# Hybrid SSD, short-convolution, Fourier and windowed attention block with gated FFN

A Trainium2 kernel in Tile, and a series of changes to it. Each change is traced through the code, then its result is given.

The kernel normalises the input, transposes and modulates it into `hT`, and feeds projections for short convolution, SSD, gates, an FFN, a Fourier branch and three attention passes. Most projections split each fp32 operand into a high and a low `float32r` part, and `mm3` adds three matmuls per product in PSUM. At the start, `ada_sum` forms per-partition partial sums on VectorE, `lanes` sums them over partitions with matmuls against `ones`, and `mod_k` and `h_k` apply the resulting scale and bias. PSUM tiles come from the pool `pp` with four `"mm"`, two `"aux"` and two `"tr"` slots, six of which `pss` holds through the first projection. Tile derives the waits from tile accesses, and `manual_schedule` covers VectorE and ScalarE in the opening block.

## The inputs

The reference program's inputs, by name, type and shape:

~~~text
x: float32 [1, 512, 1024]
c: float32 [1, 1024]
ada_w: float32 [1, 1024, 6144]
ada_b: float32 [1, 6144]
mix_pre_g: float32 [1, 1024]
mix_post_g: float32 [1, 1024]
w_in: float32 [1, 1024, 10272]
ssd_conv_w: float32 [1, 4, 3072]
ssd_conv_b: float32 [1, 3072]
ssd_dt_bias: float32 [1, 32]
ssd_a_log: float32 [1, 32]
ssd_d: float32 [1, 32]
ssd_norm_g: float32 [1, 2048]
w_ssd_out: float32 [1, 2048, 1024]
sc_conv_w: float32 [1, 3, 1024]
w_sc_out: float32 [1, 1024, 1024]
w_o: float32 [1, 1024, 1024]
ffn_pre_g: float32 [1, 1024]
ffn_post_g: float32 [1, 1024]
w_up: float32 [1, 1024, 5632]
ffn_conv_w: float32 [1, 3, 5632]
ffn_conv_b: float32 [1, 5632]
w_down: float32 [1, 2816, 1024]
norm_w_2: float32 [1024]
w_in_2: float32 [1024, 6144]
q_norm_w_2: float32 [24, 64]
k_norm_w_2: float32 [24, 64]
w_fourier_2: float32 [8, 64, 64]
w_out_2: float32 [1024, 1024]
~~~

## The kernel

This version passes the check below. Parts that the changes do not touch are left out, as marked.

~~~python
from contextlib import ExitStack
import concourse.bass as bass
import concourse.tile as tile
from concourse import mybir
from concourse._compat import with_exitstack
F32 = mybir.dt.float32
F32R = mybir.dt.float32r
I32 = mybir.dt.int32
AF = mybir.ActivationFunctionType
ALU = mybir.AluOpType
AX = mybir.AxisListType
S = 512
D = 1024
EPS = 1e-6
DI = 2048
NH = 32
DFF = 2816
KFF = DFF // 128
O_XBC = 2048
O_DT = 5120
O_SC = 5152
O_GT = 8224
@with_exitstack
def hybrid_fourier_attention_kernel(ctx: ExitStack, tc: tile.TileContext, A: dict, out: bass.AP):
# ... lines 25 to 28 left out
    cst = ctx.enter_context(tc.tile_pool(name="cst", bufs=1))
    wp = ctx.enter_context(tc.tile_pool(name="wp", bufs=2))
    hp = ctx.enter_context(tc.tile_pool(name="hp", bufs=1))
    pp = ctx.enter_context(tc.tile_pool(name="pp", bufs=2, space=bass.MemoryType.PSUM))
    sp = ctx.enter_context(tc.tile_pool(name="sp", bufs=4))
    def psum(tag):
        return pp.tile([128, 512], F32, tag=tag, bufs=4 if tag == "mm" else 2, name=tag)
    def mm(ps, l, r, start, stop):
        nc.tensor.matmul(ps, l, r, start=start, stop=stop)
    def mm3(ps, a, b, start=True, stop=True):
        mm(ps, a[0], b[0], start, False)
        mm(ps, a[0], b[1], False, False)
        mm(ps, a[1], b[0], False, stop)
    def act(o, i, f=AF.Copy, **kw):
        return nc.scalar.activation(out=o, in_=i, func=f, **kw)
    def tt(o, a, b, op):
        return nc.vector.tensor_tensor(out=o, in0=a, in1=b, op=op)
    def ts(o, a, s1, op0, s2=None, op1=None):
        if op1 is None:
            nc.vector.tensor_scalar(out=o, in0=a, scalar1=s1, scalar2=None, op0=op0)
        else:
            nc.vector.tensor_scalar(out=o, in0=a, scalar1=s1, scalar2=s2, op0=op0, op1=op1)
    def stt(o, a, s, b, op0, op1):
        nc.vector.scalar_tensor_tensor(out=o, in0=a, scalar=s, in1=b, op0=op0, op1=op1)
    MUL, ADD, SUB = ALU.mult, ALU.add, ALU.subtract
    ALL = slice(None)
    def split(src, h, l, scale=None):
        if scale is None:
            return act(h, src), tt(l, src, h.bitcast(F32), SUB)
        else:
            act(h, src, scale=scale)
            stt(l, src, scale, h.bitcast(F32), MUL, SUB)
    def cut(p, *ix):
        return tuple(t[ix] for t in p)
    def pair(pool, shape, tag, bufs=1):
        return (pool.tile(shape, F32R, tag=tag + "h", name=tag + "h", bufs=bufs),
                pool.tile(shape, F32R, tag=tag + "l", name=tag + "l", bufs=bufs))
    def rsqrt(v, w):
        t = lambda nm, dt=F32: sp.tile([128, w], dt, tag=f"rs_{nm}{w}", name=nm, bufs=1)
        y0 = t("y0", I32)
        ts(y0, v.bitcast(I32), -0.5, MUL, float(0x5F3759DF), ADD)
        y = y0.bitcast(F32)
        for last in (False, True):
            a, z, p = t("a"), t("z"), t("p")
            tt(a, y, y, MUL)
            tt(z, a, v, MUL)
            yn = t("y1" if last else "ym")
            if last:
                ts(p, z, -0.5, MUL, 1.5, ADD)
                tt(yn, p, y, MUL)
            else:
                r = t("r")
                ts(p, z, 0.375, MUL, -1.25, ADD)
                tt(r, p, z, MUL)
                stt(yn, r, 1.875, y, ADD, MUL)
            y = yn
        return y
    def rrms(ss, n, w):
        v = sp.tile([128, w], F32, tag=f"rs_v{w}", name="v", bufs=1)
        ts(v, ss, 1.0 / n, MUL, EPS, ADD)
        return rsqrt(v, w)
    def rrms2(sa, sb):
        t = lambda nm: sp.tile([128, 1], F32, tag=f"rr_{nm}", name=nm)
        v, q, y, z, p, r = (t(n) for n in "vqyzpr")
        if sa is None:
            e = eps
        else:
            e = t("e")
            ts(e, sa, D * EPS, ADD)
        act(q, sb, AF.Sqrt, bias=e)
        tt(v, sb, e, ADD)
        nc.vector.reciprocal(out=y, in_=q)
        stt(z, y, v, y, MUL, MUL)
        ts(p, z, -0.5 * D ** 0.5, MUL, 1.5 * D ** 0.5, ADD)
        tt(r, p, y, MUL)
        return r
    def wraw(w, c0, nc_, k0, nk):
        raw = wp.tile([128, nk, nc_], F32, tag="wr", name="wr")
        nc.sync.dma_start(
            out=raw, in_=w[k0 * 128:(k0 + nk) * 128, c0:c0 + nc_].rearrange("(k p) c -> p k c", p=128))
        return raw
    def wsub(raw):
        sh = [128, raw.shape[1], raw.shape[2]]
        h = wp.tile(sh, F32R, tag="wh", name="wh", bufs=4)
        l = wp.tile(sh, F32R, tag="wl", name="wl", bufs=4)
        split(raw, h, l)
        return (h, l)
    def proj_n(ps, wc, hT, sl=ALL, k0=0):
        nk = wc[0].shape[1]
        for k in range(nk):
            mm3(ps, cut(wc, ALL, k), cut(hT, ALL, k0 + k, sl), k == 0, k == nk - 1)
    def units_n(w, c0, n, hT, fin, k0=0, nk=8, l0=0, tag="mm"):
        box = {}
        per = min(2048 // (nk * 128), n)
        def unit(i):
            if i % per == 0:
                box["raw"] = wraw(w, c0 + i * 128, min(per, n - i) * 128, k0, nk)
            o = (i % per) * 128
            wc = wsub(box["raw"][:, :, o:o + 128])
            ps = psum(tag)
            proj_n(ps, wc, hT, k0=l0)
            fin(i, ps)
        return [lambda i=i: unit(i) for i in range(n)]
    def units_s(w, c0, lhs, fin, first=None, late=None):
        box = {}
        wd = 256 if first else 512
        per = 1024 // wd
        def unit(o, st):
            if st == 0 and o == 0 and first:
                box["w"] = first
            elif st == 0:
                raws = [wraw(w, c0 + o, wd, k0, 2 * per) for k0 in range(0, 8, 2 * per)]
                with after(late):
                    box["w"] = [wsub(r[:, i:i + per]) for r in raws for i in (0, per)]
            ps = psum("mm")
            for k in range(8):
                mm3(ps[:, 0:wd], cut(lhs, ALL, k, slice(st * 128, st * 128 + 128)), cut(box["w"][k // per], ALL, k % per),
                    k == 0, k == 7)
            fin(slice(o, o + wd), st, ps[:, 0:wd])
        return [lambda o=o, st=st: unit(o, st) for o in range(0, 512, wd) for st in range(4)]
    def after(ins):
        stack = ExitStack()
        for i in ins or []:
            stack.enter_context(tc.issue_after(i))
        return stack
    def weave(main, side):
        done = 0
        for i, m in enumerate(main):
            m()
            upto = (i + 1) * len(side) // len(main)
            while done < upto:
                side[done]()
                done += 1
        for f in side[done:]:
            f()
    ident = cst.tile([128, 128], F32, name="ident")
    ones = cst.tile([128, 128], F32, name="ones")
    nc.vector.memset(ones, 1.0)
    eps = cst.tile([128, 1], F32, name="eps")
    nc.vector.memset(eps, D * EPS)
    NCA, NCB, NCC, NCD = 120, 120, 88, 88
    cols = cst.tile([128, NCA + NCB + NCC + NCD], F32, name="cols")
    def v128(ap):
        return ap.rearrange("(t p) -> t p", p=128)
    def load_cols(parts, c0, n):
        st = sp.tile([128, 128], F32, tag="colst", name="colst", bufs=2)
        r = 0
        for ap, cnt in parts:
            nc.sync.dma_start(out=st[r:r + cnt, :], in_=ap)
            r += cnt
        def put():
            ps = psum("tr")
            nc.tensor.transpose(ps[:, 0:n], st[0:n, :], ident[0:n, 0:n])
            nc.vector.tensor_copy(cols[:, c0:c0 + n], ps[:, 0:n])
        return put
    C_MG, C_AB, C_SCW, C_SG, C_QW, C_KW = 0, 8, 56, 80, 96, 108
    C_CW = NCA
    C_CB = C_CW + 96
    C_FW = NCA + NCB
    C_FW2 = NCA + NCB + NCC
    C_FB = C_FW2 + 44
    def col(i, n=1):
        return cols[:, i:i + n]
    hT = (hp.tile([128, 8, S], F32R, tag="hh", name="hh"), hp.tile([128, 8, S], F32R, tag="hl", name="hl"))
    c_col = cst.tile([128, 8], F32, name="c_col")
    sds = ExitStack()
    sd = sds.enter_context(tc.tile_pool(name="sd", bufs=1))
    start = ExitStack()
    s0 = start.enter_context(tc.tile_pool(name="s0", bufs=1))
    crow = s0.tile([8, 128], F32, name="crow")
    xt = [s0.tile([128, D], F32, tag=f"x{st}", name=f"x{st}") for st in range(4)]
    sc_segs = [O_SC + D, O_SC + 2 * D, O_SC]
    raw_a, raw_w = {}, {}
    def load_x(st):
        nc.sync.dma_start(out=xt[st], in_=x_d[st * 128:(st + 1) * 128, :])
    def load_ada(k):
        t = raw_a[k] = s0.tile([128, 8, 256], F32, tag="adar", name="adar", bufs=3)
        for i, c0 in ((0, D), (1, 0)):
            nc.sync.dma_start(
                out=t[:, :, i * 128:(i + 1) * 128],
                in_=ada_w[:, c0 + k * 128:c0 + (k + 1) * 128].rearrange("(k p) c -> p k c", p=128))
    def load_w0(k):
        t = raw_w[k] = s0.tile([128, 768], F32, tag="w0r", name="w0r", bufs=3)
        for i, c0 in enumerate(sc_segs):
            nc.sync.dma_start(out=t[:, i * 256:(i + 1) * 256], in_=w_in[k * 128:(k + 1) * 128, c0:c0 + 256])
    def norm_x(st):
        sq = s0.tile([128, D], F32, tag="sq", name="sq")
        ss = sp.tile([128, 1], F32, tag="ss", name="ss")
        act(sq, xt[st], AF.Square, accum_out=ss)
        return rrms2(None, ss)
    def ada_sum(k):
        accs = [s0.tile([128, 256], F32, tag=f"ada{i}", name=f"acc{i}", bufs=2) for i in range(2)]
        for j in range(8):
            a = accs[j % 2]
            if j < 2:
                ts(a, raw_a[k][:, j, :], c_col[:, j:j + 1], MUL)
            else:
                stt(a, raw_a[k][:, j, :], c_col[:, j:j + 1], a, MUL, ADD)
        tt(accs[0], accs[0], accs[1], ADD)
        return accs[0]
    ab1 = sp.tile([128, 8], F32, tag="ab1", name="ab1", bufs=1)
    pss = [psum("mm") for _ in range(4)] + [psum("aux") for _ in range(2)]
    mod = sp.tile([128, 16], F32, tag="mod", name="mod", bufs=1)
    w0, pts = [], {}
    def split_w0(k):
        wc = pair(s0, [128, 768], "w0", 3)
        act(wc[0], raw_w[k])
        nc.gpsimd.tensor_tensor(out=wc[1], in0=raw_w[k], in1=wc[0].bitcast(F32), op=SUB)
        w0.append(wc)
    def turn_x(k, sts=range(4)):
        if k not in pts:
            pts[k] = psum("tr")
        for st in sts:
            nc.tensor.transpose(pts[k][:, st * 128:(st + 1) * 128], xt[st][:, k * 128:(k + 1) * 128], ident)
    def lanes(acc):
        ps = psum("tr")
        for i in range(2):
            mm(ps[:, i:i + 1], acc[:, i * 128:(i + 1) * 128], ones[:, 0:1], True, True)
        return ps
    def mod_k(k, ps):
        ts(mod[:, 2 * k:2 * k + 1], ps[:, 0:1], ab1[:, k:k + 1], ADD, col(C_MG + k), MUL)
        tt(mod[:, 2 * k + 1:2 * k + 2], ps[:, 1:2], col(C_AB + k), ADD)
    def h_k(k):
        sb = dict(scale=mod[:, 2 * k:2 * k + 1], bias=mod[:, 2 * k + 1:2 * k + 2])
        pt = pts.pop(k)
        act(hT[0][:, k, :], pt, AF.Identity, **sb)
        hf = s0.tile([128, S], F32, tag="hf", name="hf", bufs=2)
        act(hf, pt, AF.Identity, **sb)
        return lambda: tt(hT[1][:, k, :], hf, hT[0][:, k, :].bitcast(F32), SUB)
    with tc.manual_schedule(engines={mybir.EngineType.DVE, mybir.EngineType.Activation}):
        nc.sync.dma_start(out=crow, in_=A["c"].rearrange("o (t p) -> (o t) p", p=128))
# ... lines 260 to 272 left out
        load_w0(1)
        cps = psum("tr")
        nc.tensor.transpose(cps[:, 0:8], crow, ident[0:8, 0:8])
        act(c_col, cps[:, 0:8], AF.Silu)
        r = [norm_x(st) for st in range(2)]
        for st in range(2):
            act(xt[st], xt[st], scale=r[st])
        turn_x(0, (0, 1))
        acc = ada_sum(0)
        put()
        ps = lanes(acc)
        r = [norm_x(st) for st in (2, 3)]
        ts(ab1, col(C_AB + 8, 8), 1.0, ADD)
        mod_k(0, ps)
        for st in (2, 3):
            ts(xt[st][:, 0:256], xt[st][:, 0:256], r[st - 2], MUL)
        turn_x(0, (2, 3))
        split_w0(0)
        low = h_k(0)
        for st in (2, 3):
            act(xt[st][:, 256:], xt[st][:, 256:], scale=r[st - 2])
        acc = ada_sum(1)
        low()
        split_w0(1)
        turn_x(1)
        mod_k(1, lanes(acc))
        h_k(1)()
    def next_k(k):
        load_ada(k)
        load_w0(k)
        split_w0(k)
        turn_x(k)
        mod_k(k, lanes(ada_sum(k)))
        h_k(k)()
    def proj_k(k):
        for i, ps in enumerate(pss):
            mm3(ps, cut(w0[k], ALL, slice(i * 128, i * 128 + 128)), cut(hT, ALL, k), k == 0, k == 7)
    for k in range(8):
        if k < 6:
            next_k(k + 2)
        proj_k(k)
    start.close()
    scs = ExitStack()
    scp = scs.enter_context(tc.tile_pool(name="scp", bufs=2, side="right", reuse_waits="tile"))
# ... lines 317 to 325 left out
    def sc_tile(j, cs, ph, pb):
        t = scp.tile([128, S], F32, tag="sct", name="sct")
        tt(t, ph, cs, MUL)
        a = scp.tile([128, S], F32, tag="sca", name="sca")
        act(a, t, scale=col(C_SCW + 16 + j))
        stt(a[:, 1:], t[:, :S - 1], col(C_SCW + 8 + j), a[:, 1:], MUL, ADD)
        stt(a[:, 2:], t[:, :S - 2], col(C_SCW + j), a[:, 2:], MUL, ADD)
        tt(a, pb, a, MUL)
        split(a, scT[0][:, j, :], scT[1][:, j, :])
    def sc_evac(pc):
        cs = scp.tile([128, S], F32, tag="cs", name="cs", bufs=3)
        act(cs, pc)
        return cs
# ... lines 339 to 343 left out
        def fc(i, ps):
            box["c", i] = sc_evac(ps)
        def fh(i, ps):
            box["h", i] = ps
        def fb(i, ps, jp=jp):
            sc_tile(jp * 2 + i, box["c", i], box["h", i], ps)
# ... lines 350 to 352 left out
    for jp in range(4):
        def fg(i, ps):
            t2 = scp.tile([128, S], F32, tag="cs", name="t2", bufs=3)
            act(t2, ps, AF.Tanh, scale=0.5)
            box["g", i] = t2
        def fy(i, ps, jp=jp):
            ym = scp.tile([128, S], F32, tag="sct", name="ym")
            stt(ym, box["g", i], 1.0, ps, ADD, MUL)
            r0 = (jp * 2 + i) * 128
            nc.sync.dma_start(out=ymix_d[r0:r0 + 128, :], in_=ym)
# ... lines 363 to 365 left out
    adp = adas.enter_context(tc.tile_pool(name="adp", bufs=1, reuse_waits="tile"))
    one_r = adp.tile([128, 1], F32R, name="one_r")
    act(one_r, ones[:, 0:1])
    def ada_row(r, part, half, gain, one):
        c0 = part * D + half * 512
        sl = slice(half * 512, half * 512 + 512)
        acc = adp.tile([128, 512], F32, tag="ada", name="acc1", bufs=2)
        for k0 in (0, 4):
            raw = adp.tile([128, 4, 512], F32, tag="adr", name="adr", bufs=2)
            nc.sync.dma_start(
                out=raw, in_=ada_w[k0 * 128:(k0 + 4) * 128, c0:c0 + 512].rearrange("(k p) c -> p k c", p=128))
            for k in range(4):
                if k0 + k == 0:
                    ts(acc, raw[:, 0, :], c_col[:, 0:1], MUL)
                else:
                    stt(acc, raw[:, k, :], c_col[:, k0 + k:k0 + k + 1], acc, MUL, ADD)
        row = adp.tile([1, 2, 512], F32, tag="row", name="row")
        nc.sync.dma_start(out=row[:, 0, :], in_=A["ada_b"][:, c0:c0 + 512])
# ... lines 384 to 386 left out
        parts = pair(adp, [128, 512], "ads")
        split(acc, *parts)
        for i in range(2):
            mm(ps[0:1, :], one_r, parts[i], i == 0, i == 1)
        tt(row[:, 0, :], ps[0:1, :], row[:, 0, :], ADD)
        if gain is not None:
            stt(row[:, 0, :], row[:, 0, :], 1.0 if one else 0.0, row[:, 1, :], ADD, MUL)
        nc.sync.dma_start(out=mod_d[r:r + 1, sl], in_=row[:, 0, :])
    side = []
    for r, (part, gain, one) in enumerate(
            ((2, A["mix_post_g"], False), (3, None, False), (4, A["ffn_pre_g"], True), (5, A["ffn_post_g"], False))):
        for half in range(2):
            side.append(lambda r=r, part=part, half=half, gain=gain, one=one: ada_row(r, part, half, gain, one))
    triu = sd.tile([128, 128], F32, name="triu")
    dbc = sd.tile([128, NH], F32, name="dbc")
    N1 = lambda nm: sd.tile([128, 128], F32, name=nm)
    dt, acs, dcs, eac, cdk = (N1(n) for n in ("dt", "acs", "dcs", "eac", "cdk"))
    def dt_all(i, pdt):
        dtp = adp
        nc.sync.dma_start(out=triu, in_=A["triu"])
        nc.sync.dma_start(out=dbc, in_=A["ssd_d"].broadcast_to([128, NH]))
        dtb = dtp.tile([32, 1], F32, name="dtb")
        nc.sync.dma_start(out=dtb, in_=A["ssd_dt_bias"].rearrange("o h -> h o"))
        alog = dtp.tile([128, NH], F32, name="alog")
        nc.sync.dma_start(out=alog, in_=A["ssd_a_log"].broadcast_to([128, NH]))
        dtT = dtp.tile([32, S], F32, name="dtT")
        ts(dtT, pdt[0:32, :], dtb, ADD)
        pt = psum("tr")
        for c in range(4):
            nc.tensor.transpose(pt[:, c * 32:(c + 1) * 32], dtT[:, c * 128:(c + 1) * 128], ident[0:32, 0:32])
        ptv = pt[:, 0:128]
        N2 = lambda nm: dtp.tile([128, 128], F32, name=nm)
        rl, nx, e, den, tq, t2, pl, adt, arow, alast = (
            N2(n) for n in ("rl", "nx", "sp_e", "den", "tq", "tq2", "pl", "adt", "arow", "alast"))
        ts(rl, ptv, 0.0, ALU.max)
        ts(nx, ptv, 0.0, ALU.min)
        stt(nx, nx, 2.0, ptv, MUL, SUB)
        act(e, nx, AF.Exp)
        ts(den, e, 2.0, ADD)
        nc.vector.reciprocal(out=den, in_=den)
        tt(tq, e, den, MUL)
        tt(t2, tq, tq, MUL)
        ts(pl, t2, 1.0 / 17, MUL, 1.0 / 15, ADD)
        for n in (13, 11, 9, 7, 5, 3, 1):
            tt(pl, pl, t2, MUL)
            ts(pl, pl, 1.0 / n, ADD)
        tt(pl, pl, tq, MUL)
        stt(dt, pl, 2.0, rl, MUL, ADD)
        ea = dtp.tile([128, NH], F32, name="ea")
        act(ea, alog, AF.Exp)
        v3 = lambda t: t.rearrange("p (c h) -> p c h", c=4)
        tt(v3(adt), v3(dt), ea.unsqueeze(1).to_broadcast([128, 4, NH]), MUL)
        ts(adt, adt, -1.0, MUL)
        pa = psum("tr")
        mm(pa[:, 0:128], triu, adt, True, True)
# ... lines 442 to 459 left out
    accp = acc_s.enter_context(tc.tile_pool(name="accp", bufs=1, side="right", reuse_waits="tile"))
    yacc = accp.tile([128, 8, S], F32, name="yacc")
    ssd = ExitStack()
    s1 = ssd.enter_context(tc.tile_pool(name="s1", bufs=1, reuse_waits="tile"))
    def hb(t, c, g):
        return t[:, c * 32 + g * 8:c * 32 + g * 8 + 8].unsqueeze(2).to_broadcast([128, 8, 64])
    def h8(t):
        return t.rearrange("p (h d) -> p h d", h=8)
    def conv_silu(ps, t, a):
        act(a, ps, AF.Identity, scale=col(C_CW + 72 + t), bias=col(C_CB + t))
        for j in (1, 2, 3):
            stt(a[:, j:], ps[:, :S - j], col(C_CW + (3 - j) * 24 + t), a[:, j:], MUL, ADD)
        act(a, a, AF.Silu)
        return a
    def transposes(src):
        ps = psum("tr")
        for c in range(4):
            nc.tensor.transpose(ps[:, c * 128:(c + 1) * 128], src[:, c * 128:(c + 1) * 128], ident)
        return ps
    G = [dict() for _ in range(4)]
    def xs_units(g):
        def fin(i, ps):
            if i == 0:
                G[g]["xs"] = s1.tile([128, 4, 512], F32, tag="xs", name="xs", bufs=2)
            a = conv_silu(ps, g * 4 + i, s1.tile([128, S], F32, tag="cv", name="cv", bufs=3))
            act(G[g]["xs"][:, :, i * 128:(i + 1) * 128], transposes(a).rearrange("p (c n) -> p c n", c=4))
        return units_n(w_in, O_XBC + g * 512, 4, hT, fin)
    def bc_units(g):
        def fb(i, ps):
            bT = conv_silu(ps, 16 + g, s1.tile([128, S], F32, tag="bT", name="bT", bufs=2))
            G[g]["B"] = bT
            G[g]["Bn"] = pair(s1, [128, S], "Bn")
            split(transposes(bT), *G[g]["Bn"])
        def fc(i, ps):
            G[g]["C"] = conv_silu(ps, 20 + g, s1.tile([128, S], F32, tag="cT", name="cT", bufs=1))
            G[g]["Cp"] = pair(s1, [128, S], "Cp")
            split(G[g]["C"], *G[g]["Cp"])
        return units_n(w_in, O_XBC + DI + g * 128, 1, hT, fb) + units_n(w_in, O_XBC + DI + 512 + g * 128, 1, hT, fc)
    def z_units(g):
        def fin(sl, st, ps):
            z = s1.tile([128, 512], F32, tag="z", name="z", bufs=5)
            act(z, ps, AF.Silu)
            G[g].setdefault("z", []).append(z)
        return units_s(w_in, g * 512, hT, fin)
    def ssd_steps(g):
        q = G[g]
        st_ = {}
        def scores():
            ps = psum("aux")
            for c in range(4):
                sl = slice(c * 128, (c + 1) * 128)
                mm(ps[:, sl], q["B"][:, sl], q["C"][:, sl], True, True)
            q["scm"] = s1.tile([128, 4, 128], F32, tag="scm", name="scm")
            tt(q["scm"], ps.rearrange("p (c l) -> p c l", c=4), triu.unsqueeze(1).to_broadcast([128, 4, 128]), MUL)
            q["ss"] = sp.tile([128, 4], F32, tag="ss4", name="ss4", bufs=2)
        def prep(c):
            m = s1.tile([128, 8, 128], F32, tag="m", name="m", bufs=2)
            r0 = (c * 32 + g * 8) * 128
            nc.sync.dma_start(out=m.rearrange("p h l -> p (h l)"), in_=arow_d[:, r0:r0 + 1024].broadcast_to([128, 1024]))
            for h in range(8):
                ci = c * 32 + g * 8 + h
                ts(m[:, h, :], m[:, h, :], acs[:, ci:ci + 1], SUB, 0.0, ALU.min)
            act(m, m, AF.Exp)
            tt(m, m, q["scm"][:, c, :].unsqueeze(1).to_broadcast([128, 8, 128]), MUL)
            xd = s1.tile([128, 512], F32, tag="xd", name="xd", bufs=2)
            tt(h8(xd), h8(q["xs"][:, c, :]), hb(dt, c, g), MUL)
            st_[c] = m, xd
        def states(c):
            xdd = s1.tile([128, 512], F32, tag="xdd", name="xdd")
# ... lines 529 to 533 left out
            new = s1.tile([128, 512], F32, tag="state", name="state", bufs=2)
# ... lines 535 to 542 left out
        def out_y(c):
# ... lines 544 to 548 left out
            y = s1.tile([128, 512], F32, tag="y", name="y", bufs=2)
            tt(h8(y), h8(q["xs"][:, c, :]), dbc[:, g * 8:g * 8 + 8].unsqueeze(2).to_broadcast([128, 8, 64]), MUL)
            tt(y, yd, y, ADD)
            if c:
                yo = psum("aux")
                mm3(yo, cut(q["Cp"], ALL, slice(c * 128, (c + 1) * 128)), st_["sp"])
                yt = s1.tile([128, 512], F32, tag="yt", name="yt")
                tt(h8(yt), h8(yo), hb(eac, c, g), MUL)
# ... lines 557 to 559 left out
            act(y, z, AF.Square, accum_out=q["ss"][:, c:c + 1])
            st_["state"], st_["sp"] = st_.get("new"), st_.get("np")
        def norm():
            r = rrms(q["ss"], 512, 4)
            for c in range(4):
                ts(q["z"][c], q["z"][c], r[:, c:c + 1], MUL)
            q["yT"] = pair(accp, [128, 4, S], "yT")
        def out_t(i):
            pt = psum("tr")
            for c in range(4):
                nc.tensor.transpose(pt[:, c * 128:(c + 1) * 128], q["z"][c][:, i * 128:(i + 1) * 128], ident)
            split(pt, q["yT"][0][:, i, :], q["yT"][1][:, i, :], col(C_SG + g * 4 + i))
        steps = [scores, lambda: prep(0)]
        for c in range(4):
            if c < 3:
                steps += [lambda c=c: prep(c + 1), lambda c=c: states(c)]
            steps.append(lambda c=c: out_y(c))
        steps.append(norm)
        steps += [lambda i=i: out_t(i) for i in range(4)]
        return steps
    def so_units(g):
        def fin(n, ps):
            if g == 0:
                act(yacc[:, n, :], ps)
            else:
                tt(yacc[:, n, :], ps, yacc[:, n, :], ADD)
        box = {}
        def unit(n):
            if n % 4 == 0:
                box["raw"] = wraw(A["w_ssd_out"][0], n * 128, 512, g * 4, 4)
            if n % 2 == 0:
                o = (n % 4) * 128
                box["w"] = wsub(box["raw"][:, :, o:o + 256])
            ps = psum("mm")
            for k in range(4):
                mm3(ps, cut(box["w"], ALL, k, slice((n % 2) * 128, (n % 2) * 128 + 128)), cut(G[g]["yT"], ALL, k),
                    k == 0, k == 3)
            fin(n, ps)
        return [lambda n=n: unit(n) for n in range(8)]
    def gate_units(n0, nn):
        def fin(n, ps):
            t1 = s1.tile([128, S], F32, tag="cv", name="t1g", bufs=3)
            act(t1, ps, AF.Tanh, scale=0.5)
            nc.sync.dma_start(out=gate_d[(n0 + n) * 128:(n0 + n + 1) * 128, :], in_=t1)
        return units_n(w_in, O_GT + n0 * 128, nn, hT, fin)
# ... lines 605 to 616 left out
    gr = grs.enter_context(tc.tile_pool(name="gr", bufs=1, reuse_waits="tile"))
    def row_tile(pool, ap, nm):
        t = pool.tile([128, D], F32, tag=nm, name=nm, bufs=1)
        nc.sync.dma_start(out=t, in_=ap.broadcast_to([128, D]))
        return t
    mixs = ExitStack()
    mp = mixs.enter_context(tc.tile_pool(name="mp", bufs=2, reuse_waits="tile"))
    gg1 = row_tile(mp, mod_d[0:1, :], "gg1")
    sh2, a2 = (row_tile(mp, mod_d[i:i + 1, :], nm) for i, nm in ((1, "sh2"), (2, "a2")))
    mixT = pair(mp, [128, 8, S], "mixT")
    f1 = [mp.tile([128, 512], F32, tag=f"f{st}", name=f"f{st}", bufs=1) for st in range(4)]
    po = [psum("mm") for _ in range(4)]
    box = {}
    for n in range(8):
# ... lines 631 to 637 left out
        t1 = mp.tile([128, S], F32, tag="t1", name="t1r")
        nc.sync.dma_start(out=t1, in_=gate_d[n * 128:(n + 1) * 128, :])
        ym = mp.tile([128, S], F32, tag="ym", name="ymr")
# ... lines 641 to 645 left out
        tt(yacc[:, n, :], py, yacc[:, n, :], ADD)
        stt(t1, t1, 1.0, yacc[:, n, :], ADD, MUL)
        tt(t1, t1, ym, ADD)
        split(t1, mixT[0][:, n, :], mixT[1][:, n, :], 0.5)
# ... lines 650 to 656 left out
    def new_hT(nm):
        return (hp.tile([128, 8, S], F32R, tag="hh", name=nm + "h"), hp.tile([128, 8, S], F32R, tag="hl", name=nm + "l"))
    def second_half(op, W, k0, lhs, f, part, load, gg, store, a, b, dst, ahead, scratch):
# ... lines 660 to 662 left out
        for st in range(4):
            xr = op.tile([128, D], F32, tag="xr", name="xr", bufs=3)
            load(xr, st)
            xrs.append(xr)
            ss = op.tile([128, 2], F32, tag=f"ss{st}", name=f"ss{st}")
# ... lines 668 to 671 left out
        def go(w, st, k):
            mm3(pss[st], cut(lhs[k], ALL, slice(st * 128, st * 128 + 128)), w, k == 0, k == nk - 1)
# ... lines 674 to 684 left out
        def head(st):
# ... lines 686 to 696 left out
            s3 = sp.tile([128, 2], F32, tag="s3", name="s3")
            xa = op.tile([128, D], F32, tag="xa", name="xa", bufs=2)
            for h, src in ((0, f[st]), (1, t)):
                sl = slice(h * 512, h * 512 + 512)
                stt(xr[:, sl], src, r, xr[:, sl], MUL, ADD)
                act(q, xr[:, sl], AF.Square, accum_out=s3[:, h:h + 1])
                nc.gpsimd.tensor_tensor(out=xa[:, sl], in0=xr[:, sl], in1=a[:, sl], op=MUL)
            store(xr, st)
            return xa, s3
        def tail(st, xa, s3):
            r = rrms2(s3[:, 0:1], s3[:, 1:2])
            sc = slice(st * 128, (st + 1) * 128)
            for h in range(2):
                sl = slice(h * 512, h * 512 + 512)
                if b is None:
                    ts(xa[:, sl], xa[:, sl], r, MUL)
                else:
                    stt(xa[:, sl], xa[:, sl], r, b[:, sl], MUL, ADD)
                pt = psum("tr")
                for k in range(4):
# ... lines 717 to 727 left out
    fw = fws.enter_context(tc.tile_pool(name="fw", bufs=1, side="right", reuse_waits="tile"))
    wcs0 = {}
    w_up, w_down = A["w_up"][0], A["w_down"][0]
    def ffn_ahead():
        for i, c0 in enumerate((0, DFF)):
            raw = wraw(w_up, c0, 256, 0, 8)
            for j in range(2):
                wcs0[i, j] = pair(fw, [128, 8, 128], f"w{i}{j}")
                split(raw[:, :, j * 128:(j + 1) * 128], *wcs0[i, j])
    with tc.tile_pool(name="op1", bufs=1, side="right", reuse_waits="tile") as op:
        ends = second_half(op, A["w_o"][0], 0, [cut(mixT, ALL, k) for k in range(8)], f1, None,
                    lambda t, st: nc.sync.dma_start(out=t, in_=x_d[st * 128:(st + 1) * 128, :]), gg1,
                    lambda t, st: nc.sync.dma_start(out=x1_d[st * 128:(st + 1) * 128, :], in_=t), a2, sh2, h2T, ffn_ahead,
                    lambda i: mp.tile([128, S], F32, tag=("t1", "ym")[i], name="sc"))
    mixs.close()
    ff = ExitStack()
    fp = ff.enter_context(tc.tile_pool(name="fp", bufs=2, reuse_waits="tile"))
    part = [[fp.tile([128, 512], F32, tag=f"pt{st}{h}", name=f"pt{st}{h}", bufs=1) for st in range(4)] for h in range(2)]
    def conv3(ps, t, nm):
        a = fp.tile([128, S], F32, tag=nm, name=nm)
        act(a, ps, AF.Identity, scale=col(C_FW2 + t), bias=col(C_FB + t))
        stt(a[:, 1:], ps[:, :S - 1], col(C_FW + 44 + t), a[:, 1:], MUL, ADD)
        stt(a[:, 2:], ps[:, :S - 2], col(C_FW + t), a[:, 2:], MUL, ADD)
        return a
    def perm(t):
        return t.rearrange("p (i a b) -> p b a i", a=4, b=4)
    def bai(t):
        return t.rearrange("p (b a i) -> p b a i", a=4, b=4)
# ... lines 756 to 758 left out
    KA = 12
    def ffn_pair(n, pg, pv):
        ga = conv3(pg, n, "ga")
        act(ga, ga, AF.Silu)
        va = conv3(pv, KFF + n, "va")
        tt(ga, ga, va, MUL)
        f = pair(fp, [128, S], "fT", KA)
        act(bai(f[0]), perm(ga))
        tt(bai(f[1]), perm(ga), bai(f[0].bitcast(F32)), SUB)
        fT.append(f)
# ... lines 769 to 820 left out
    def load_x1(t, b):
        v = x1_d.rearrange("(i a b) d -> b a i d", a=4, b=4)
        nc.sync.dma_start(out=t, in_=v[b])
    qws = ExitStack()
    qw = qws.enter_context(tc.tile_pool(name="qw", bufs=1, side="right", reuse_waits="tile"))
    wq0 = []
    def q_ahead():
        raw = wraw(A["w_in_2"], 1024, 256, 0, 8)
        for j in range(2):
            wq0.append(pair(qw, [128, 4, 256], f"wq{j}"))
            split(raw[:, j * 4:j * 4 + 4], *wq0[j])
    with tc.tile_pool(name="op2", bufs=1, side="right", reuse_waits="tile") as op:
        ends = second_half(op, w_down, KA, fT[KA:], part[0], part[1], load_x1, gg2,
                    lambda t, st: nc.sync.dma_start(out=x2_d[st * 128:(st + 1) * 128, :], in_=t), nw, None, hnT, q_ahead,
                    lambda i: fp.tile([128, S], F32, tag=("ga", "va")[i], name="sc"))
    ff.close()
    grs.close()
    w2 = A["w_in_2"]
    a0 = ctx.enter_context(tc.tile_pool(name="a0", bufs=1, reuse_waits="tile"))
    wqk = a0.tile([128, 24], F32, name="wqk")
    act(wqk[:, 0:12], col(C_QW, 12), scale=0.125)
    nc.vector.tensor_copy(wqk[:, 12:24], col(C_KW, 12))
    aqs = ExitStack()
    aq = aqs.enter_context(tc.tile_pool(name="aq", bufs=1, reuse_waits="tile"))
    ff32 = a0.tile([128, 4, S], F32, name="ff32")
    stat = [a0.tile([128, 4, 2, 4, 2], F32, name=f"st{c}") for c in range(3)]
    st0 = a0.tile([128, 4, 4, 4], F32, name="st0p")
# ... lines 848 to 851 left out
    def qk_units(c, n, cell):
        nm = "qk"[n]
        def fin(sl, st, ps):
            h0, nh = sl.start // 64, (sl.stop - sl.start) // 64
            if h0 == 0:
                if st == 0:
                    cell["n" + nm] = []
                    cell["s" + nm] = a0.tile([128, 32], F32, tag="ssq", name="ssq", bufs=2)
                cell["n" + nm].append(aq.tile([128, 512], F32, tag="qn", name="qn" + nm, bufs=8))
            act(cell["n" + nm][st][:, sl], ps)
            sq = aq.tile([128, 512], F32, tag="sq", name="sq", bufs=2)
            act(sq[:, sl], ps, AF.Square)
            o = st * 8 + h0
            nc.vector.tensor_reduce(out=cell["s" + nm][:, o:o + nh], in_=sq[:, sl].rearrange("p (h d) -> p h d", h=nh), axis=AX.X, op=ADD)
        kw = dict(first=wq0, late=ends[3]) if c == n == 0 else {}
        return units_s(w2, 1024 + n * 1536 + c * 512, hnT, fin, **kw)
    def qk_steps(c, n, cell):
        nm = "qk"[n]
        def norm():
            r = rrms(cell["s" + nm], 64, 32)
            for st in range(4):
                t = cell["n" + nm][st]
                tt(h8(t), h8(t), r[:, st * 8:st * 8 + 8].unsqueeze(2).to_broadcast([128, 8, 64]), MUL)
            cell[nm] = []
        def tr(p):
            pt = psum("tr")
            for st in range(4):
                nc.tensor.transpose(pt[:, st * 128:(st + 1) * 128], cell["n" + nm][st][:, p * 128:(p + 1) * 128], ident)
            d = aq.tile([128, S], F32, tag=f"{nm}T", name=f"{nm}T", bufs=6)
            w = wqk[:, n * 12 + c * 4 + p:n * 12 + c * 4 + p + 1]
            if c == 0:
                act(perm(d), bai(pt), scale=w)
            else:
                act(d, pt, scale=w)
            cell[nm].append(d)
        return [norm] + [lambda p=p: tr(p) for p in range(4)]
    def v_units(c, cell):
        def fin(sl, st, ps):
            if st == 0:
                if c == 0:
                    cell["vt"] = [aq.tile([128, 512], F32, tag="qn", name="vt", bufs=8) for _ in range(4)]
                else:
                    cell["v"] = av.tile([128, 5, 512], F32, tag="v", name="v", bufs=2)
            act(cell["vt"][st] if c == 0 else cell["v"][:, st, :], ps)
            if c == 0:
                dv = v_d.rearrange("(i a b) n -> b a i n", a=4, b=4)
                nc.sync.dma_start(out=dv[st], in_=cell["vt"][st])
                if st == 3:
                    v = cell["v"] = av.tile([128, 5, 512], F32, tag="v", name="v", bufs=2)
# ... lines 901 to 906 left out
    def attn_steps(c, cell):
        W = 256 if c == 0 else 128
        nb = 512 // W
        box = {}
        def span(b):
            return 64 if c == 0 and b == 0 else 0, 192 if c == 0 and b == 3 else W
        def scores(p, b0):
            if b0 == 0:
                box["bias", p] = av.tile([128, 2 * W], F32, tag="bias", name="bias", bufs=2)
# ... lines 916 to 927 left out
        def bank(p, e, b0):
# ... lines 929 to 931 left out
            P_ = av.tile([128, 512], F32, tag="P", name="P", bufs=4)
            for j in range(nb):
# ... lines 934 to 938 left out
                sl = slice(j * W + lo, j * W + hi)
                nm = stat[c][:, p, 0, b0 + j, e:e + 1]
                nc.vector.tensor_tensor_reduce(
                    out=P_[:, sl], in0=ps[:, sl], in1=bias[:, e * W + lo:e * W + hi],
                    scale=-1.0, scalar=3.0e38, op0=ADD, op1=ALU.min, accum_out=nm)
                act(P_[:, sl], P_[:, sl], AF.Exp, scale=-1.0, bias=nm, accum_out=stat[c][:, p, 1, b0 + j, e:e + 1])
            box[p, e, b0] = P_
        def turn(p, e, b0):
            P_ = box.pop((p, e, b0))
            PT = av.tile([128, 512], F32, tag="PT", name="PT", bufs=2)
# ... lines 949 to 959 left out
        def pv(p, b0):
            v, po = cell["v"], box["po", p]
            PT = [turn(p, e, b0) for e in range(2)]
            n = W // 128
            for j in range(nb):
                b = b0 + j
                for i in range(n):
                    pc = (j * n + i) * 128
                    for e in range(2):
                        h = 2 * p + e
                        mm(po[e * 64:e * 64 + 64, b * 128:b * 128 + 128], v[:, b + i, h * 64:h * 64 + 64],
                           PT[e][:, pc:pc + 128], i == 0, i == n - 1)
        def fin(p):
            o = av.tile([128, 512], F32, tag="o", name="o", bufs=2)
            if c == 0:
                act(bai(o), perm(box["po", p]))
            else:
                act(o, box["po", p])
            if c < 2:
                nc.sync.dma_start(out=o_d[c, p], in_=o)
            else:
                cell["o", p] = o
        def stats(p):
            nc.sync.dma_start(out=s0_d[p].rearrange("(b q) (s e) -> q s b e", b=4, s=2), in_=stat[0][:, p])
            nc.sync.dma_start(out=st0[:, p], in_=s0_d[p].rearrange("(i a b) j -> a i b j", a=4, b=4))
        at = [(p, b0) for p in range(4) for b0 in range(0, 4, nb)]
        both = lambda p, b0: [lambda e=e: bank(p, e, b0) for e in range(2)]
        steps = both(*at[0])
        for i, a in enumerate(at):
            p = a[0]
            end = i + 1 == len(at) or at[i + 1][0] != p
            if end and c == 0:
                steps.append(lambda p=p: stats(p))
            if end and c == 2:
                steps.append(lambda p=p: weights(p))
            if i + 1 < len(at):
                steps += both(*at[i + 1])
            steps.append(lambda a=a: pv(*a))
            if end:
                steps.append(lambda p=p: fin(p))
                if c == 2:
                    steps.append(lambda p=p: combine(p))
        return steps
    yT2 = {}
    wb = {}
    def weights(p):
        f3 = lambda nm: a0.tile([128, 4, 2], F32, tag=nm, name=nm, bufs=2)
# ... lines 1007 to 1010 left out
        ws = a0.tile([128, 3, 4, 2], F32, tag="wc", name="wc", bufs=2)
# ... lines 1012 to 1019 left out
        wn = a0.tile([128, 2, 3, 4], F32, tag="wn", name="wn", bufs=2)
# ... lines 1021 to 1024 left out
        wr = a0.tile([24, 128], F32, tag="wrow", name="wrow", bufs=2)
        nc.vector.tensor_copy(wr, pt[0:24, 0:128])
        nc.sync.dma_start(out=w_d[p], in_=wr)
        t = wb[p] = av.tile([128, 3, 512], F32, tag="wb", name="wb")
# ... lines 1029 to 1031 left out
    def combine(p):
        os_ = []
        for c in range(2):
            o = av.tile([128, 512], F32, tag=f"ol{c}", name=f"ol{c}")
# ... lines 1036 to 1044 left out
        yT2[4 + p] = tuple(aq.tile([128, S], F32R, tag=nm + "T", name="ya" + nm, bufs=6) for nm in "qk")
# ... lines 1046 to 1048 left out
    fo = fos.enter_context(tc.tile_pool(name="fo", bufs=1, reuse_waits="tile"))
    H = 258
    fbox = {}
    def fourier_tables():
        dft = fo.tile([64, 128], F32, name="dft")
        nc.sync.dma_start(out=dft, in_=A["dft_c"])
        wfo = fo.tile([64, 8, 64], F32, name="wfo")
        nc.sync.dma_start(out=wfo, in_=A["w_fourier_2"].rearrange("g c d -> c g d"))
        tb = fo.tile([128, 2, 2, H], F32, name="tb")
        nc.sync.dma_start(out=tb, in_=A["dft_s"].rearrange("(k p) t h -> p t k h", p=128))
        alt = fo.tile([1, H], F32, name="alt")
        nc.sync.dma_start(out=alt, in_=A["dft_alt"])
        mf = fo.tile([128, 4, 2, 128], F32, name="mf")
        nc.gpsimd.memset(mf, 0.0)
        for t in range(2):
# ... lines 1064 to 1067 left out
            od = fo.tile([64, 4, 64], F32, tag="od", name="od", bufs=2)
# ... lines 1069 to 1071 left out
    def fourier_fold(i, ps):
        un = fo.tile([128, S], F32, tag="un", name="un", bufs=2)
        act(perm(un), bai(ps))
        ue = fo.tile([128, 384], F32, tag="ue", name="ue", bufs=2)
        uo = fo.tile([128, 256], F32, tag="uo", name="uo", bufs=2)
        rev = un[:, 511:256:-1]
        tt(ue[:, 1:256], un[:, 1:256], rev, ADD)
        tt(uo[:, 1:256], un[:, 1:256], rev, SUB)
        nc.gpsimd.memset(uo[:, 0:1], 0.0)
        nc.vector.tensor_copy(ue[:, 0:1], un[:, 0:1])
        nc.vector.tensor_copy(ue[:, 256:384], un[:, 256:384])
        fbox[i] = (ue, uo)
    def fourier_steps(i):
        def ch():
# ... lines 1086 to 1092 left out
            ve = fo.tile([128, 384], F32, tag="ve", name="ve", bufs=1)
            vo = fo.tile([128, 256], F32, tag="vo", name="vo", bufs=1)
# ... lines 1095 to 1097 left out
        def sq():
# ... lines 1099 to 1106 left out
            o = fo.tile([128, H], F32, tag="fo_o", name="fo_o", bufs=1)
# ... lines 1108 to 1122 left out
    av = aqs.enter_context(tc.tile_pool(name="av", bufs=1, reuse_waits="tile"))
    yp = ctx.enter_context(tc.tile_pool(name="yp", bufs=1, side="right", reuse_waits="tile"))
# ... lines 1125 to 1133 left out
    def silu2(o, ps):
        act(o, ps, AF.Tanh, scale=0.5)
        stt(o, o, 1.0, ps, ADD, MUL)
    def fg(i, ps):
        g = yp.tile([128, S], F32, tag="gs", name="gs", bufs=4)
        silu2(g, ps)
        yT2["g", i] = g
    def ff_(i, ps):
        g = yp.tile([128, S], F32, tag="gf", name="gf", bufs=1)
        silu2(g, ps)
        tt(bai(g), bai(g), perm(ff32[:, i, :]), MUL)
        yT2[i] = tuple(aq.tile([128, S], F32R, tag="qn", name="yf", bufs=8) for _ in range(2))
        split(g, *yT2[i], 0.5)
    weave(units_n(w2, 5632, 4, hnT, fg) + units_n(w2, 512, 4, hnT, ff_), attn_steps(2, cells[2]))
    op = ctx.enter_context(tc.tile_pool(name="op3", bufs=1, side="right", reuse_waits="tile"))
    ov = out.rearrange("o (i a b) d -> b a (o i) d", a=4, b=4)
    for half in range(2):
        raws = [wraw(A["w_out_2"], half * 512, 512, k0, 4) for k0 in (0, 4)]
        wcs = [wsub(raws[k // 2][:, (k % 2) * 2:(k % 2) * 2 + 2]) for k in range(4)]
        for st in range(4):
# ... lines 1154 to 1156 left out
            xr = op.tile([128, 512], F32, tag="xo", name="xo", bufs=3)
# ... lines 1158 to 1187 left out
_INS = ["x", "c", "ada_w", "ada_b", "mix_pre_g", "mix_post_g", "w_in", "ssd_conv_w", "ssd_conv_b",
# ... lines 1189 to 1191 left out
def kernel(**inputs):
# ... lines 1193 to 1199 left out
    for name, a in given.items():
        arrays[f"in_{name}_dram"] = a
        args[name] = nc.dram_tensor(f"in_{name}_dram", a.shape, mybir.dt.from_np(a.dtype), kind="ExternalInput").ap()
    o = nc.dram_tensor("out_0_dram", (1, S, D), F32, kind="ExternalOutput").ap()
# ... lines 1204 to 1208 left out
~~~

## The check

Each version is built for the chip and then run in the instruction-level simulator with its race detector on. The run must end, and the outputs must be finite and agree with the reference within bounds. A version can fail by a data race (a PSUM bank conflict among them), a semaphore race, a deadlock, NaN or inf, wrong values, a read of memory that it has not written, or a refusal by the build. The simulator fills memory that was never written with NaN and refuses most reads of bytes that still belong to an earlier tile. Tile gives a tile its slot at its first write; tiles of one tag take their slots in the order in which the code first writes them, while other ready work may be reordered; a deadlock over slots is found when the kernel is built.

## Change 1, to the kernel above

~~~diff
--- before.py
+++ after.py
@@ -278,9 +278,8 @@
         for st in range(2):
             act(xt[st], xt[st], scale=r[st])
         turn_x(0, (0, 1))
-        acc = ada_sum(0)
+        ps = lanes(ada_sum(0))
         put()
-        ps = lanes(acc)
         r = [norm_x(st) for st in (2, 3)]
         ts(ab1, col(C_AB + 8, 8), 1.0, ADD)
         mod_k(0, ps)
~~~

The change issues the two matmuls of `lanes` on the result of `ada_sum(0)` before `put()` instead of after it. Two things are to be checked: whether the `ps` of `put()` can get a `"tr"` slot without waiting on an instruction that is ordered after `put()`, and whether `cols` is written before `ts(ab1, ...)` and `mod_k(0, ps)` read it.

`psum` gives the tag `"tr"` two slots. The printed part of the block first writes its `"tr"` tiles in this order: `cps`, then `pts[0]` in `turn_x(0, (0, 1))`, then the `ps` of `lanes`, then the `ps` of `put()`. `cps` has its last reader in `act(c_col, cps[:, 0:8], AF.Silu)`, so its slot passes to `lanes`, whose matmuls need only `ada_sum(0)` and `ones`. The slots are then held by `pts[0]` and by the tile of `lanes`, and the transpose in `put()` needs a third.

`cols` is written by `nc.vector.tensor_copy(cols[:, c0:c0 + n], ps[:, 0:n])` in `put()`, and the code puts this ahead of its readers `ts(ab1, ...)` and `mod_k(0, ps)`. That order closes the circle. The tile of `lanes` is freed only when `mod_k(0, ps)` has read it, and `pts[0]` only after `h_k(0)`, which reads the `mod` columns of `mod_k(0, ps)`. Both releases need `cols`, `cols` needs the copy, the copy needs the transpose, and the transpose needs one of those two slots. Nothing in this circle can move.

Verdict: it deadlocks.

Result: the version deadlocked.

~~~text
DeadlockException: Deadlock detected!
Tile tr_179 (needed by I-180, InstMatmult from kernel.py::181) is waiting for a slot of tag 'tr' (without tag= or offset=, a tile's tag is its name) of pool 'pp' (bufs=2); all of that tag's slots are held by tr_162, tr_176.
Tile adar_367 (needed by I-368, InstDMACopy from kernel.py::207) is waiting for a slot of tag 'adar' (without tag= or offset=, a tile's tag is its name) of pool 's0' (bufs=3); all of that tag's slots are held by adar_120, adar_259, adar_313.
Tile w0r_370 (needed by I-371, InstDMACopy from kernel.py::213) is waiting for a slot of tag 'w0r' (without tag= or offset=, a tile's tag is its name) of pool 's0' (bufs=3); all of that tag's slots are held by w0r_123, w0r_262, w0r_316.
[cut]
~~~

## Change 2, to the kernel above

~~~diff
--- before.py
+++ after.py
@@ -64,14 +64,17 @@
         return (pool.tile(shape, F32R, tag=tag + "h", name=tag + "h", bufs=bufs),
                 pool.tile(shape, F32R, tag=tag + "l", name=tag + "l", bufs=bufs))
     def rsqrt(v, w):
-        t = lambda nm, dt=F32: sp.tile([128, w], dt, tag=f"rs_{nm}{w}", name=nm, bufs=1)
+        t = lambda nm, dt=F32: sp.tile([128, w], dt, tag=f"rs_{nm}{w}", name=nm, bufs=4 if w == 1 else 1)
         y0 = t("y0", I32)
         ts(y0, v.bitcast(I32), -0.5, MUL, float(0x5F3759DF), ADD)
         y = y0.bitcast(F32)
         for last in (False, True):
             a, z, p = t("a"), t("z"), t("p")
-            tt(a, y, y, MUL)
-            tt(z, a, v, MUL)
+            if w == 1:
+                stt(z, y, v, y, MUL, MUL)
+            else:
+                tt(a, y, y, MUL)
+                tt(z, a, v, MUL)
             yn = t("y1" if last else "ym")
             if last:
                 ts(p, z, -0.5, MUL, 1.5, ADD)
@@ -84,7 +87,7 @@
             y = yn
         return y
     def rrms(ss, n, w):
-        v = sp.tile([128, w], F32, tag=f"rs_v{w}", name="v", bufs=1)
+        v = sp.tile([128, w], F32, tag=f"rs_v{w}", name="v", bufs=4 if w == 1 else 1)
         ts(v, ss, 1.0 / n, MUL, EPS, ADD)
         return rsqrt(v, w)
     def rrms2(sa, sb):
@@ -240,12 +243,10 @@
             pts[k] = psum("tr")
         for st in sts:
             nc.tensor.transpose(pts[k][:, st * 128:(st + 1) * 128], xt[st][:, k * 128:(k + 1) * 128], ident)
-    def lanes(acc):
+    def mod_k(k, acc):
         ps = psum("tr")
         for i in range(2):
             mm(ps[:, i:i + 1], acc[:, i * 128:(i + 1) * 128], ones[:, 0:1], True, True)
-        return ps
-    def mod_k(k, ps):
         ts(mod[:, 2 * k:2 * k + 1], ps[:, 0:1], ab1[:, k:k + 1], ADD, col(C_MG + k), MUL)
         tt(mod[:, 2 * k + 1:2 * k + 2], ps[:, 1:2], col(C_AB + k), ADD)
     def h_k(k):
@@ -279,30 +280,29 @@
             act(xt[st], xt[st], scale=r[st])
         turn_x(0, (0, 1))
         acc = ada_sum(0)
+        r = norm_x(2)
+        ts(xt[2], xt[2], r, MUL)
         put()
-        ps = lanes(acc)
-        r = [norm_x(st) for st in (2, 3)]
         ts(ab1, col(C_AB + 8, 8), 1.0, ADD)
-        mod_k(0, ps)
-        for st in (2, 3):
-            ts(xt[st][:, 0:256], xt[st][:, 0:256], r[st - 2], MUL)
+        mod_k(0, acc)
+        r = norm_x(3)
+        ts(xt[3][:, 0:256], xt[3][:, 0:256], r, MUL)
         turn_x(0, (2, 3))
         split_w0(0)
         low = h_k(0)
-        for st in (2, 3):
-            act(xt[st][:, 256:], xt[st][:, 256:], scale=r[st - 2])
+        act(xt[3][:, 256:], xt[3][:, 256:], scale=r)
         acc = ada_sum(1)
         low()
         split_w0(1)
         turn_x(1)
-        mod_k(1, lanes(acc))
+        mod_k(1, acc)
         h_k(1)()
     def next_k(k):
         load_ada(k)
         load_w0(k)
         split_w0(k)
         turn_x(k)
-        mod_k(k, lanes(ada_sum(k)))
+        mod_k(k, ada_sum(k))
         h_k(k)()
     def proj_k(k):
         for i, ps in enumerate(pss):
~~~

The change folds the matmuls of `lanes` into `mod_k`, normalises `xt[2]` before `put()` and `xt[3]` after `mod_k(0, acc)`, and gives `rsqrt` and `rrms` a separate case for `w == 1`. Two things are to be checked: whether every column of `xt[2]` and `xt[3]` is scaled exactly once before `turn_x` reads it, and whether the `"tr"` tiles find free slots in the new order.

`ts(xt[2], xt[2], r, MUL)` scales all 1024 columns of `xt[2]`, and no later line scales that tile. For `xt[3]`, `ts` covers columns 0 to 255 and `act(xt[3][:, 256:], xt[3][:, 256:], scale=r)` the rest; both use the `r` rebound by `norm_x(3)`. `turn_x(0, (2, 3))` reads columns 0 to 127 and `turn_x(1)` columns 128 to 255, after the `ts`. Columns from 256 on are first transposed in `next_k(2)`, after the `act`. Each column is scaled once before its transpose. The printed calls of `rrms` pass widths 4 and 32, so they keep the two `tt`.

The two `"tr"` slots serve `cps`, `pts[0]`, the `ps` of `put()`, then the `ps` inside `mod_k(0, acc)`. `cps` is freed by the `Silu`, and `put()` takes its slot. The copy to `cols` frees that slot for `mod_k`, whose `ts` and `tt` free it again. `pts[0]` leaves through `h_k(0)`. From there one `pts[k]` and one `mod_k` tile alternate, and `norm_x(2)` needs nothing from `put()`.

Verdict: it passes the check.

Result: the version passed the check.

## Change 3, to the kernel above

~~~diff
--- before.py
+++ after.py
@@ -295,7 +295,7 @@
         low()
         split_w0(1)
         turn_x(1)
-        mod_k(1, lanes(acc))
+        mod_k(1, acc)
         h_k(1)()
     def next_k(k):
         load_ada(k)
~~~

The change passes `acc`, the result of `ada_sum(1)`, to `mod_k(1, ...)` directly instead of passing `lanes(acc)`. Two things are to be checked: whether the `"tr"` slots still turn over in order around `pts[1]` with one tile fewer, and whether columns 0 and 1 of the tile that `mod_k` reads hold the complete scale and bias sums for the 128 output lanes.

After `h_k(0)` has read `pts[0]` and `mod_k(0, ps)` its own tile, both `"tr"` slots come free. `turn_x(1)` takes one for `pts[1]`. The next `"tr"` tile in the code is now `pts[2]` in `next_k(2)`, which takes the other; the tile of `lanes(ada_sum(2))` follows when `h_k(1)` has read `pts[1]`. `h_k(1)` needs `mod_k(1, acc)`, which uses no PSUM tile, so the slots turn over without a circle.

`mod_k` reads `ps[:, 0:1]` and `ps[:, 1:2]`, and `ps` is now `accs[0]` in SBUF, of shape [128, 256]. Partition p there holds the summed products of `raw_a[1]` and `c_col` for eight of the 1024 input rows, with the output lane along the free axis. `lanes` would contract the partitions and put the lane on the partition axis, as matmul's `lhsT.T @ rhs` does. Without it, column 0 holds 128 unsummed parts of scale lane 0 and column 1 those of scale lane 1; the bias part starts at column 128. `h_k(1)` applies these numbers to channels 128 to 255 of `hT`, which every projection from `hT` sums over, so the result is wrong.

Verdict: it gives wrong values.

Result: the version gave wrong values.

~~~text
output 0 (1, 512, 1024): relative error 7.018e-01 (under 2e-2 is asked for); farthest at (0, 0, 15): 52.71175765991211 for -71.63179016113281
~~~

## Change 4, to the kernel above

~~~diff
--- before.py
+++ after.py
@@ -302,7 +302,7 @@
         load_w0(k)
         split_w0(k)
         turn_x(k)
-        mod_k(k, lanes(ada_sum(k)))
+        mod_k(k, ada_sum(k))
         h_k(k)()
     def proj_k(k):
         for i, ps in enumerate(pss):
~~~

The change makes `next_k` pass the result of `ada_sum(k)` to `mod_k` directly, without the call of `lanes`. Two things are to be checked: whether `ps[:, 0:1]` and `ps[:, 1:2]` in `mod_k` are the per-lane sums over all partitions for `k` from 2 to 7, and whether the `ada0` slot is released in time for later calls of `ada_sum`.

`ada_sum(k)` returns `accs[0]`, an SBUF tile of shape [128, 256] built by eight steps over `raw_a[k][:, j, :]` with `c_col[:, j:j + 1]` and one `tt` of the two accumulators. Partition p holds the contribution of the eight rows j * 128 + p; lanes run along the free axis, scale in columns 0 to 127 and shift in 128 to 255. The sum over the 128 partitions was the work of the two matmuls in `lanes`, which `next_k` no longer calls. In `mod_k`, `ps[:, 0:1]` is thus the unsummed scale lane 0 and `ps[:, 1:2]` the unsummed scale lane 1, for `k` from 2 to 7. For these `k`, `mod_k` reads no shift column.

The tag `ada0` has two slots. For `k` from 2 to 7, the `ts` and `tt` of `mod_k` are the last readers of each tile and depend on nothing that a later `ada_sum` makes, so its slot is released in time and nothing blocks.

The run therefore goes on with wrong `mod` columns 4 to 15. Both `act` in `h_k` use them, so channels 256 to 1023 of `hT`, six blocks of eight, carry a false scale and bias into every projection.

Verdict: it gives wrong values.

Result: the version gave wrong values.

~~~text
output 0 (1, 512, 1024): relative error 1.045e+00 (under 2e-2 is asked for); farthest at (0, 0, 290): 55.981021881103516 for -132.59390258789062
~~~
